# A change to a kernel

A Trainium2 kernel in Tile. Each change is traced through the code before it is run; then its result is given, and at the end why.

## The inputs

From the reference program:

~~~python
D_MODEL = 1024
BATCH = 1
SEQ = 128
DEPTH = 2
DEC_BATCH = 1
DEC_SEQ = 256
PAST_LEN = 128
GRID_W = 64
Q_BLOCK = 128
ROPE_BASE = 10000.0
EPS = 1e-6
N_BRANCH = 4
BRANCH_DIM = 256
RWKV_HEADS = 4
RWKV_HEAD_DIM = 64
RWKV_DIM = RWKV_HEADS * RWKV_HEAD_DIM
RWKV_DECAY_RANK = 64
RWKV_ICLR_RANK = 64
RWKV_GATE_RANK = 128
RWKV_GN_EPS = 64e-5
MLA_HEADS = 4
MLA_NOPE = 64
MLA_ROPE = 32
MLA_VDIM = 64
MLA_Q_RANK = 256
MLA_KV_RANK = 128
GQA_HEADS = 4
GQA_KV_HEADS = 2
GQA_HEAD_DIM = 64
NA_HEADS = 4
NA_HEAD_DIM = 64
NA_DIM = NA_HEADS * NA_HEAD_DIM
NA_WIN_H = 8
NA_WIN_W = 16
FFN_DIM = ((8 * D_MODEL + 3 * 256 - 1) // (3 * 256)) * 256
IN_WIDTHS = (RWKV_DIM, RWKV_DIM, RWKV_DIM, 2 * RWKV_DECAY_RANK, 2 * RWKV_ICLR_RANK, RWKV_GATE_RANK,
             MLA_Q_RANK, MLA_KV_RANK, MLA_ROPE,
             GQA_HEADS * GQA_HEAD_DIM, GQA_KV_HEADS * GQA_HEAD_DIM, GQA_KV_HEADS * GQA_HEAD_DIM,
             NA_DIM, NA_DIM, NA_DIM,
             N_BRANCH * D_MODEL)
~~~

The reference program's inputs, by name, type and shape:

~~~text
x_prompt: float32 [1, 128, 1024]
x_sample: float32 [1, 256, 1024]
c: float32 [1, 1024]
state_rwkv: float32 [1, 2, 2, 4, 64, 64]
cache_mla_ckv: float32 [1, 2, 128, 128]
cache_mla_kpe: float32 [1, 2, 128, 32]
cache_gqa_k: float32 [1, 2, 128, 2, 64]
cache_gqa_v: float32 [1, 2, 128, 2, 64]
cache_na_k: float32 [1, 2, 128, 4, 64]
cache_na_v: float32 [1, 2, 128, 4, 64]
c_ctx: float32 [1024]
w_mod: float32 [2, 1024, 6144]
b_mod: float32 [2, 6144]
norm_mix_pre: float32 [2, 1024]
norm_mix_post: float32 [2, 1024]
norm_ffn_pre: float32 [2, 1024]
norm_ffn_post: float32 [2, 1024]
w_in: float32 [2, 1024, 6944]
rwkv_w0: float32 [2, 2, 256]
rwkv_w2: float32 [2, 2, 64, 256]
rwkv_a0: float32 [2, 2, 256]
rwkv_a2: float32 [2, 2, 64, 256]
rwkv_g2: float32 [2, 128, 256]
rwkv_k_k: float32 [2, 256]
rwkv_k_a: float32 [2, 256]
rwkv_r_k: float32 [2, 4, 64]
rwkv_ln_g: float32 [2, 256]
rwkv_ln_b: float32 [2, 256]
mla_q_norm: float32 [2, 256]
mla_w_uq: float32 [2, 256, 384]
mla_kv_norm: float32 [2, 128]
mla_w_ukv: float32 [2, 128, 512]
gqa_q_norm: float32 [2, 64]
gqa_k_norm: float32 [2, 64]
na_rel_bias: float32 [2, 4, 15, 31]
w_branch: float32 [2, 4, 256, 1024]
w_out: float32 [2, 1024, 1024]
ffn_w_gate: float32 [2, 1024, 2816]
ffn_w_up: float32 [2, 1024, 2816]
ffn_w_down: float32 [2, 2816, 1024]
~~~

## The kernel

This version passes the check below. Parts that the changes do not touch are left out, as marked.

~~~python
import math
from contextlib import ExitStack
import numpy as np
import concourse.bass as bass
import concourse.tile as tile
from concourse import mybir
F32 = mybir.dt.float32
F32R = mybir.dt.float32r
I32 = mybir.dt.int32
AF = mybir.ActivationFunctionType
OP = mybir.AluOpType
AX = mybir.AxisListType
PSUM = bass.MemoryType.PSUM
DRAM = bass.MemoryType.DRAM
L = 2
D = 1024
KD = 8
NP = 128
NL = 256
NT = NP + NL
FM = 22
# ... lines 22 to 29 stand in the diff
        "wlo": r(768, 896), "alo": r(896, 1024), "glo": r(1024, 1152),
        "k0": r(256, 384), "k1": r(384, 512), "r0": r(0, 128), "r1": r(128, 256),
        "va": np.concatenate([r(512, 768), r(1536, 1568)]),
        "vb": np.concatenate([r(1952, 2080), r(2592, 2848)]),
        "cq0": r(1152, 1280), "cq1": r(1280, 1408), "ckv": r(1408, 1536),
        "gq0": np.concatenate([r(1568, 1632), r(1696, 1760)]),
        "gq1": np.concatenate([r(1632, 1696), r(1760, 1824)]),
        "gk": r(1824, 1952),
        "nq0": r(2080, 2208), "nq1": r(2208, 2336), "nk0": r(2336, 2464), "nk1": r(2464, 2592),
# ... lines 39 to 43 left out
COLS = _cols()
# ... lines 45 to 47 left out
def layer_plan(l):
    out = []
    def gemm(kind, what, nk, width):
        for k, n in _split_k(nk, width):
            out.append((kind, l, what, k, n, width))
# ... lines 53 to 64 stand in the diff
        if i == 8:
            for n in ("cq0", "cq1", "ckv"):
# ... lines 67 to 73 stand in the diff
                out.append(("br", l, (b, m // 2), 0, 2, 256))
    for m in range(8):
        gemm("out", m, KD, 128)
# ... lines 77 to 84 stand in the diff
def whole_plan():
# ... lines 86 to 99 stand in the diff
        if b == BR_C:
            a = a.reshape(4, 64, D)[[0, 2, 1, 3]].reshape(256, D)
        a = a[:, h * 256:(h + 1) * 256].reshape(2, 128, 2, 128).transpose(1, 2, 0, 3)
    else:
        src = {"out": "w_out", "gate": "ffn_w_gate", "up": "ffn_w_up", "down": "ffn_w_down"}[kind]
        a = _tile_rows(w[src][l], k, n)[:, :, what * 128:(what + 1) * 128]
    return a.reshape(128, -1)
C_IDENT, C_PERM, C_COSG, C_SING, C_ROPEM, C_KPE = 0, 128, 256, 512, 768, 1024
# ... lines 108 to 110 left out
def constants():
# ... lines 112 to 121 left out
    cg, sg = tables(64)
# ... lines 123 to 143 left out
    c0 = np.clip(q - 8, 0, 48)
# ... lines 145 to 160 left out
V_BMOD, V_NPRE, V_NPOST, V_FPRE, V_FPOST = 0, 48, 56, 64, 72
V_W0, V_A0, V_KK, V_KA, V_RK, V_QN, V_KVN, V_GQ, V_GK = 80, 84, 88, 90, 92, 94, 96, 97, 98
NVEC = 100
# ... lines 164 to 167 left out
def host_arrays(w):
    def fm(a):
        return a.reshape(-1, 128).T
    vec, small, cache, state, kpe, ckv = [], [], [], [], [], []
    for l in range(L):
# ... lines 173 to 204 left out
        c[:, K_NV:K_NV + 256] = w["cache_na_v"][0, l].reshape(128, 256)
        cache.append(c)
        ckv.append(w["cache_mla_ckv"][0, l].T)
        kpe.append(w["cache_mla_kpe"][0, l].T)
        st = w["state_rwkv"][0, l].reshape(2, 2, 2, 64, 64)
        state.append(st.transpose(2, 4, 1, 0, 3).reshape(128, 256))
    x = np.concatenate([w["x_prompt"][0], w["x_sample"][0]], 0)
    cc = np.zeros((128, KD, 32), np.float32)
    cc[:, :, 0] = fm(w["c_ctx"])
# ... lines 214 to 219 stand in the diff
        "kpe": np.stack(kpe), "ckv": np.stack(ckv), "state": np.stack(state),
        "ln": np.concatenate([w["rwkv_ln_g"], w["rwkv_ln_b"]], 1),
        "relb": w["na_rel_bias"].reshape(L, 4 * 465),
        "const": constants(),
        "eye": solve_identity(),
    }
OUTS = {
    "y": (128, KD, NT), "state_o": (L, 2, 128, 2, 64), "ckv_o": (L, 128, 128), "kpe_o": (L, 128, 32),
    "gk_o": (L, 128, 128), "gv_o": (L, 128, 128), "nk_o": (L, 2, 128, 128), "nv_o": (L, 128, 256),
}
def build(tc, I, O):
    nc = tc.nc
    es = ExitStack()
    ent = es.enter_context
# ... lines 234 to 240 stand in the diff
    def dap(t, off, ap):
        return bass.AP(tensor=t.tensor, offset=t.offset + off, ap=ap)
    def bank(tag, bufs, name="bank"):
        return PS.tile([128, 512], F32, name=name, tag=tag, bufs=bufs)
    def bk_mm():
        return bank("mm", 2)
    def bk_md():
        return bank("md", 1)
# ... lines 249 to 252 left out
    flip = [0]
    def bk_rw(which=None):
        if which is None:
            flip[0] ^= 1
# ... lines 257 to 263 stand in the diff
    PLAN = whole_plan()
    offs = np.concatenate([[0], np.cumsum([128 * u[4] * u[5] for u in PLAN])]).tolist()
    RB, HB = 3, 4
    st = {"fetched": 0, "ptr": 0}
    raws, halves, raw_done = {}, {}, set()
    def fetch():
        while st["fetched"] < len(PLAN):
            i = st["fetched"]
            if i >= RB and i - RB not in raw_done:
                break
            n = PLAN[i][4] * PLAN[i][5]
            r = PP.tile([128, 1024], F32, name="raw", tag="raw", bufs=RB)
            nc.scalar.dma_start(r[:, :n], dap(I["w"], offs[i], [[n, 128], [1, n]]))
            raws[i] = r
            st["fetched"] += 1
# ... lines 279 to 290 left out
    def split_to(n):
        while hst["split"] < min(n, len(HALVES)):
# ... lines 293 to 297 left out
            sl = slice(k * wd, (k + nk) * wd)
# ... lines 299 to 310 left out
    def take_half(i):
        h = hst["used"]
# ... lines 313 to 315 left out
        hst["used"] += 1
        return halves.pop(h), HALVES[h]
    def next_unit(key):
        i = st["ptr"]
# ... lines 320 to 328 stand in the diff
        p = {}
        p["vec"] = PP.tile([128, NVEC], F32, name="vec", tag="vec", bufs=2)
        dma(p["vec"], I["vec"][l])
        p["small"] = PP.tile([128, NSMALL], F32, name="small", tag="small")
        dma(p["small"], I["small"][l])
        p["cache"] = PP.tile([128, NCACHE], F32, name="cache", tag="cache")
        dma(p["cache"], I["cache"][l])
        p["ln"] = PP.tile([128, 512], F32, name="ln", tag="ln")
        dma(p["ln"], dap(I["ln"][l], 0, [[0, 128], [1, 512]]))
        v = p["vec"]
        p["half"] = PP.tile([128, 8], F32, name="half", tag="half", bufs=2)
        V.tensor_scalar(p["half"], v[:, V_W0:V_W0 + 8], 0.5, None, op0=OP.mult)
        p["ka1"] = PP.tile([128, 4], F32, name="ka1", tag="ka1", bufs=2)
# ... lines 342 to 351 stand in the diff
            V.tensor_mul(t, y, y)
            V.scalar_tensor_tensor(t, t, -0.5, x, op0=OP.mult, op1=OP.mult)
            V.scalar_tensor_tensor(y, t, 1.5, y, op0=OP.add, op1=OP.mult)
    def small_tile(n, key, bufs=6):
        t = PP.tile([128, 32], F32, name="tiny", tag="tiny_" + key, bufs=bufs)
        return t[:, :n]
    def rstd_of(ps, n, eps, key="m"):
        x, y, t = small_tile(n, key), small_tile(n, key + "y", 2), small_tile(n, key)
        V.tensor_scalar(x, ps, eps, None, op0=OP.add)
        newton(x, y, t)
# ... lines 362 to 406 stand in the diff
        q = PP.tile([128, 8, 2], F32, name="Q", tag="Q", bufs=2)
        V.tensor_mul(q, m[:, o + 16:o + 24, :], v[:, c:c + 8, None].to_broadcast([128, 8, 2]))
        return q
    def sq_tile():
        return PP.tile([128, NT], F32, name="sq", tag="sq", bufs=2)
    def sum_sq(ps, sq, m, n):
        for t in range(3):
# ... lines 414 to 451 stand in the diff
        nk = len(xs)
        k = 0
        while k < nk:
            u = next_unit(key)
            assert PLAN[u][3] == k
            left = PLAN[u][4]
            while left:
                (hi, lo), (_, _, hn, _) = take_half(u)
                for j in range(hn):
                    wh, wl = hi[:, j * 128:(j + 1) * 128], lo[:, j * 128:(j + 1) * 128]
                    xh, xl = xs[k]
                    T.matmul(ps[:, :n], wh, xh, start=(k == 0), stop=False)
                    T.matmul(ps[:, :n], wh, xl, start=False, stop=False)
                    T.matmul(ps[:, :n], wl, xh, start=False, stop=(k == nk - 1))
                    k += 1
                    yield
                left -= hn
        evac(ps)
    def gemm_tok(key, xs, width, evac):
        ps = [bk_mm(), bk_mm(), bk_md()]
        k = 0
        while k < KD:
            u = next_unit(key)
            left = PLAN[u][4]
            while left:
                (hi, lo), (_, _, hn, _) = take_half(u)
                for j in range(hn):
                    wh, wl = hi[:, j * width:(j + 1) * width], lo[:, j * width:(j + 1) * width]
                    for t in range(3):
                        xh, xl = (a[:, t * 128:(t + 1) * 128] for a in xs[k])
                        T.matmul(ps[t][:, :width], xh, wh, start=(k == 0), stop=False)
                        T.matmul(ps[t][:, :width], xh, wl, start=False, stop=False)
                        T.matmul(ps[t][:, :width], xl, wh, start=False, stop=(k == KD - 1))
                    k += 1
# ... lines 486 to 491 stand in the diff
        def advance(i):
# ... lines 493 to 499 stand in the diff
            if callable(q):
                n = 0
                while not q():
                    for i in range(len(sides)):
                        advance(i)
                    n += 1
                    assert n < 5000, "a side never gets ready"
                continue
            for i in range(len(sides)):
                wait[i] -= 1
                if wait[i] <= 0:
                    advance(i)
        while len(done) < len(sides):
            for i in range(len(sides)):
# ... lines 514 to 519 stand in the diff
        def zt(tag):
            return M.tile([128, NT], F32, name=tag, tag=tag)
        vA = M.tile([128, 3, 288], F32, name="vA", tag="v4")
        vB = M.tile([128, 3, 384], F32, name="vB")
        vd = PD.tile([2, NT, 256], F32, name="vd", tag="vd", bufs=2)
        gates, brs = {}, {}
        ztags = {"wlo": "zw", "alo": "za", "glo": "zg", "k0": "z0", "r0": "z1", "k1": "z2", "r1": "z3",
                 "nq0": "z4", "nq1": "z5", "nk0": "z6", "nk1": "z7", "gq0": "z8", "gq1": "z9", "gk": "z10",
                 "cq0": "z4", "cq1": "z6"}
        def z_evac(name):
            def f(ps):
                if name == "ckv":
                    Z[name] = M.tile([128, 512], F32, name="ck")
                    dma(Z[name][:, NT:], I["ckv"][l])
                    S.activation(Z[name][:, :NT], ps[:, :NT], AF.Copy)
                    return
                Z[name] = zt(ztags[name])
                if name == "wlo":
                    S.activation(Z[name], ps[:, :NT], AF.Tanh)
                elif name == "glo":
                    S.activation(Z[name], ps[:, :NT], AF.Tanh, scale=0.5)
                    V.tensor_scalar(Z[name], Z[name], 0.5, 0.5, op0=OP.mult, op1=OP.add)
                elif name in ("nq0", "nq1"):
                    S.activation(Z[name][:, 0:NP], ps[:, 0:NP], AF.Copy)
                    S.activation(rev(Z[name][:, NP:NT]), blocks(ps[:, NP:NT]), AF.Copy)
                else:
                    S.activation(Z[name], ps[:, :NT], AF.Copy)
            return f
# ... lines 548 to 551 left out
        def va_evac(ps):
# ... lines 553 to 557 left out
        def vb_evac(ps):
            for t in range(3):
                S.activation(vB[:, t, :], ps[t][:, :384], AF.Copy)
            dma(O["gv_o"][l], vB[:, 0, 0:128])
            dma(O["nv_o"][l], vB[:, 0, 128:384])
            Z["vb"] = vB
        def gate_evac(b, m):
            def f(ps):
                gates[b, m] = M.tile([128, NT], F32, name="gate", tag="gate", bufs=LAG + 2)
                S.activation(gates[b, m], ps[:, :NT], AF.Tanh, scale=0.5)
# ... lines 568 to 593 stand in the diff
                    if merged is None:
                        merged = merged_of()
                        mref.append(merged)
                    hi, lo = take_half(next_unit(("br", l, (b, m1 // 2))))[0]
                    for m in (m1 - 1, m1):
                        ps = bk_mm()
                        for k in range(2):
                            o = (m % 2) * 256 + k * 128
                            xh, xl = brs[b, k][:, 0, :], brs[b, k][:, 1, :]
                            T.matmul(ps[:, :NT], hi[:, o:o + 128], xh, start=(k == 0), stop=False)
                            T.matmul(ps[:, :NT], hi[:, o:o + 128], xl, start=False, stop=False)
                            T.matmul(ps[:, :NT], lo[:, o:o + 128], xh, start=False, stop=(k == 1))
                            yield
                        gt = gates.pop((b, m))
                        if b == GATE_ORDER[0]:
                            V.scalar_tensor_tensor(merged[:, m, :], gt, 1.0, ps[:, :NT], op0=OP.add, op1=OP.mult)
                        else:
                            V.scalar_tensor_tensor(gt, gt, 1.0, ps[:, :NT], op0=OP.add, op1=OP.mult)
                            (G if m % 2 else V).tensor_add(merged[:, m, :], merged[:, m, :], gt)
                    if m1 == 7:
                        ready.add(("used", b))
        def out_tile(b, k):
            tag = "brX" if b in (BR_D, BR_B) else "brY"
            brs[b, k] = M.tile([128, 2, NT], F32R, name=tag, tag=tag, bufs=2)
            return brs[b, k]
        def hi_lo(dst, ps):
            S.activation(dst[:, 0, :], ps, AF.Copy)
            V.tensor_sub(dst[:, 1, :], ps, dst[:, 0, :].bitcast(F32))
# ... lines 622 to 630 left out
        def attention(b, scale, prep, q_of, k_of, v_of, bias_of=None):
            for pr in range(2):
# ... lines 633 to 650 left out
                def soft(unit, ps):
# ... lines 652 to 659 left out
                    S.activation(e[:, 256:384], ps[:, 256:384], AF.Copy, scale=scale)
                    mx, nb, sm, rc = (small_tile(1, "a") for _ in range(4))
                    V.reduce_max(mx, e, axis=AX.X)
                    V.tensor_scalar(nb, mx, -1.0, None, op0=OP.mult)
                    S.activation(e, e, AF.Exp, bias=nb, accum_out=sm)
                    V.reciprocal(rc, sm)
                    V.tensor_scalar(e, e, rc, None, op0=OP.mult)
                    return e
                def transp(unit, e):
# ... lines 669 to 676 stand in the diff
                def pv(unit, pt):
                    par, qb = unit
                    n = 1 if qb < 0 else 3
                    c = 0 if qb < 0 else 128 + qb * 128
# ... lines 681 to 712 left out
        def side_attention():
            yield from attention_d()
            yield from attention_c()
            yield from attention_b()
        def attention_d():
            yield from wait_z("nq0", "nk0")
            bts = {}
            def prep(pr):
                yield from wait_z(f"nq{pr}", f"nk{pr}")
# ... lines 722 to 733 left out
                yield from wait_z("vb")
# ... lines 735 to 746 left out
        def head_norm(names, gains):
            ps = bk_at()
            n = len(names)
            for i, nm in enumerate(names):
                sq = sq_tile()
                S.activation(sq, Z[nm], AF.Square)
                for t in range(3):
                    c = (i * 3 + t) * 2
                    T.matmul(ps[:, c:c + 2], sq[:, t * 128:(t + 1) * 128], ones(5, 2), start=True, stop=True)
                yield 2
            r = rstd_of(ps[:, 0:6 * n], 6 * n, 1e-6, "a")
            yield 3
# ... lines 759 to 768 stand in the diff
        def attention_c():
            yield from wait_z("gq0", "gq1", "gk")
            yield from head_norm(["gq0", "gq1", "gk"], [V_GQ, V_GQ, V_GK])
            dma(O["gk_o"][l], Z["gk"][:, 0:128])
            for nm in ("gk", "gq0", "gq1"):
                z = Z[nm][:, NP:NT]
                pb = bk_at()
                T.matmul(pb[:, 0:NL], cst[:, C_PERM:C_PERM + 128], z, start=True, stop=True)
# ... lines 777 to 793 left out
        def attention_b():
            yield from wait_z("va")
# ... lines 796 to 808 left out
            yield from wait_z("cq0", "cq1", "ckv")
# ... lines 810 to 818 left out
            for i, nm in enumerate(("cq0", "cq1")):
                sq = sq_tile()
# ... lines 821 to 825 left out
            sq = sq_tile()
# ... lines 827 to 831 left out
            pb = bk_at()
# ... lines 833 to 836 left out
            pb = bk_at()
# ... lines 838 to 877 left out
                h = pr * 2 + par
                return vm[:, j, h * 64:h * 64 + 64]
            yield from attention(BR_B, 96 ** -0.5, prep, q_of, k_of, v_of)
# ... lines 881 to 886 stand in the diff
        def chunk(g, d, i):
            if d == 0:
                return (4 + i) if g == 0 else i
# ... lines 890 to 896 left out
        def rwkv_pair(pr):
            def e4(shape, name):
                return M.tile(shape, F32, name=name, tag="e4", bufs=4)
            def t6(name):
                return M.tile([128, 2, 12, 64], F32, name=name, tag="t6", bufs=4)
            def flat(t, d):
                return t[:, d, :]
            yield from wait_z("wlo", "alo", f"k{pr}")
# ... lines 905 to 915 left out
            sq = sq_tile()
            S.activation(sq, kk, AF.Square)
            ps = bk_rw()
            for t in range(3):
                T.matmul(ps[:, 2 * t:2 * t + 2], sq[:, t * 128:(t + 1) * 128], ones(3, 2), start=True, stop=True)
            yield 2
            r = rstd_of(ps[:, 0:6], 6, 1e-12, "w")
            cx = e4([128, 2, NT], "cx")
            mask = cst[:, C_SCAN:C_SCAN + NT]
            V.tensor_tensor_scan(cx[:, 0, :], lw[:, 0, 0:384], mask, 0.0, op0=OP.add, op1=OP.mult)
            V.tensor_tensor_scan(cx[:, 1, ::-1], lw[:, 1, 385:1:-1], mask, 0.0, op0=OP.add, op1=OP.mult)
# ... lines 927 to 935 stand in the diff
            ei = e4([128, 2, NT], "ei")
            S.activation(ei, lwv, AF.Exp, scale=-1.0)
            S.activation(lwv, lwv, AF.Exp)
            S.activation(cx, cx, AF.Exp)
            yield 3
            gs = M.tile([128, 24], F32, name="gs", tag="gs", bufs=2)
# ... lines 942 to 958 left out
            yield from wait_z(f"r{pr}")
            bk_ = t6("BK")
# ... lines 961 to 966 left out
            rr = Z[f"r{pr}"]
# ... lines 968 to 972 left out
            for d in range(2):
# ... lines 974 to 976 left out
                S.activation(a[:, d, :], ps[:, :NT], AF.Tanh, scale=0.5,
                             bias=half[:, 4 + d * 2 + pr:4 + d * 2 + pr + 1])
# ... lines 979 to 995 left out
            amf, btf = (t.rearrange("p d c j -> p (d c) j") for t in (am, bt))
            for bi in range(3):
                ps = bk_rw().rearrange("p (c j) -> p c j", j=64)
                for s in range(8):
                    d, c = divmod(bi * 8 + s, 12)
                    for par in range(2):
                        rows = slice(par * 64, par * 64 + 64)
                        T.matmul(ps[rows, s, :], bk_[rows, d, c, :], kr_[rows, d, c, :], start=True, stop=True)
                V.tensor_mul(amf[:, bi * 8:bi * 8 + 8, :], ps, msk)
                yield 2
            bd = PD.tile([48, 32, 32], F32, name="bd", tag="bd", bufs=2)
            for par in range(2):
                dma(bd[par * 24:par * 24 + 24].rearrange("s r c -> r s c"), amf[par * 64:par * 64 + 32, :, 0:32])
            bm = e4([96, 32, 32], "bm")
            for h in range(2):
                dma(bm[h * 48:h * 48 + 48], bd)
# ... lines 1012 to 1025 stand in the diff
            if pr == 0:
                vr = e4([128, 3, 256], "vr")
                for t in range(3):
                    ps = bk_rw()
                    T.matmul(ps[:, 0:256], cst[:, C_FLIP:C_FLIP + 128], vA[:, 2 - t, 0:256], start=True, stop=True)
                    S.activation(vr[:, t, :], ps[:, 0:256], AF.Copy)
                dma(vd[1].rearrange("(t p) v -> p t v", p=128), vr)
            for par in range(2):
                rows = slice(par * 64 + 32, par * 64 + 64)
# ... lines 1035 to 1057 left out
            sS = M.tile([128, 4, 64], F32, name="S", tag="S", bufs=2)
# ... lines 1059 to 1063 left out
            for i in range(8):
# ... lines 1065 to 1069 left out
                for idx in range(n):
                    g, d = IDX[idx]
                    c = chunk(g, d, i)
                    for par in range(2):
                        rows = slice(par * 64, par * 64 + 64)
# ... lines 1075 to 1083 left out
                for idx in range(n):
                    g, d = IDX[idx]
                    c = chunk(g, d, i)
                    for par in range(2):
                        rows = slice(par * 64, par * 64 + 32)
# ... lines 1089 to 1093 left out
                for idx in range(n):
                    g, d = IDX[idx]
                    c = chunk(g, d, i)
                    for par in range(2):
                        rows = slice(par * 64, par * 64 + 64)
                        T.matmul(sp[rows, idx, :], bt[rows, d, c, :], uv[rows, s0 + idx, :], start=True, stop=True)
                for idx in range(n):
                    g, d = IDX[idx]
                    c = chunk(g, d, i)
                    for par in range(2):
                        hi = slice(par * 64, par * 64 + 32)
                        lo = slice(par * 64 + 32, par * 64 + 64)
                        T.matmul(ry[lo, idx, :], am[hi, d, c, 32:64], uv[hi, s0 + idx, :], start=False, stop=True,
                                 skip_group_check=True)
                sn = M.tile([128, 4, 64], F32, name="S", tag="S", bufs=2)
# ... lines 1109 to 1115 left out
                if i in (3, 7):
                    for par in range(2):
                        rows = slice(par * 64 + 32, par * 64 + 64)
# ... lines 1119 to 1125 left out
            yf = e4([128, 3, 128], "yf")
# ... lines 1127 to 1137 left out
            yield from wait_z("glo")
# ... lines 1139 to 1161 left out
            V.tensor_mul(yf, yf, lng[:, None, :].to_broadcast([128, 3, 128]))
            V.tensor_add(yf, yf, lnb[:, None, :].to_broadcast([128, 3, 128]))
            V.tensor_mul(v6(vv), v6(vv), b6(bsum))
            V.tensor_add(yf, yf, vv)
            yield 2
            pg = bk_rw()
# ... lines 1168 to 1183 stand in the diff
            h = PP.tile([128, 2, NT], F32R, name="hk", tag="hk", bufs=8)
            S.activation(h[:, 0, :], merged[:, k, :], AF.Copy, scale=0.5)
            V.scalar_tensor_tensor(h[:, 1, :], merged[:, k, :], 0.5, h[:, 0, :].bitcast(F32),
                                   op0=OP.mult, op1=OP.subtract)
            ms.append((h[:, 0, :], h[:, 1, :]))
        return ms
    def drive(gen):
        for _ in gen:
            pass
    def out_gemm(kind, l, xs, q, work, ztag):
        ps2 = bk_rw()
        mg = []
        pend = []
        def evac(m):
            def f(ps):
                sq = sq_tile()
# ... lines 1200 to 1206 left out
        for m in range(8):
            i = 0
            for _ in gemm((kind, l, m), xs, evac(m)):
                i += 1
                if i == 4 and pend:
                    sq, mm = pend.pop()
                    sum_sq(ps2, sq, mm, 8)
# ... lines 1214 to 1229 stand in the diff
            hs = pre_norm(x, ps, a, b, M)
            xd = PD.tile([128, KD, NT], F32, name="xd", tag="xd", bufs=2)
            dma(xd, x)
            def merged_of():
                return PP.tile([128, KD, NT], F32, name="merged", tag="xm")
            ms = mixer(l, x, xd, hs, M, merged_of)
# ... lines 1236 to 1247 stand in the diff
                    gp = {}
                    def keep(ps, gp=gp):
                        gp["g"] = ps
                    yield from gemm(("gate", l, m), hs, keep)
                    th = M.tile([128, NT], F32, name="th", tag="th", bufs=2)
                    S.activation(th, gp["g"][:, :NT], AF.Tanh, scale=0.5)
                    V.scalar_tensor_tensor(th, th, 1.0, gp["g"][:, :NT], op0=OP.add, op1=OP.mult)
                    yield from gemm(("up", l, m), hs, keep)
                    V.scalar_tensor_tensor(th, th, 0.5, gp["g"][:, :NT], op0=OP.mult, op1=OP.mult)
                    h = M.tile([128, 2, NT], F32R, name=f"hid{m}", tag=f"hid{m}")
# ... lines 1258 to 1269 stand in the diff
    from concourse.bass_utils import run_bass_kernel_spmd as _run
    w = {k: np.asarray(v) for k, v in inputs.items()}
    arrays = {"in_" + k: np.ascontiguousarray(a) for k, a in host_arrays(w).items()}
    nc = _bacc.Bacc("TRN2", target_bir_lowering=False, num_devices=1)
    I = {k[3:]: nc.dram_tensor(k, a.shape, mybir.dt.from_np(a.dtype), kind="ExternalInput").ap()
         for k, a in arrays.items()}
    O = {k: nc.dram_tensor("out_" + k, s, F32, kind="ExternalOutput").ap() for k, s in OUTS.items()}
# ... lines 1277 to 1281 left out
    so = r["state_o"].reshape(L, 2, 2, 64, 2, 64)
    so = so.transpose(0, 4, 1, 2, 5, 3).reshape(1, L, 2, 4, 64, 64)
# ... lines 1284 to 1290 left out
~~~

## The check

Each version is built for the chip and then run in the instruction-level simulator with its race detector on. The run must end, and the outputs must be finite and agree with the reference within bounds. A version can fail by a data race, a semaphore race, a deadlock, NaN or inf, wrong values, a read of memory that it has not written, or a refusal by the build. The simulator fills memory that was never written with NaN and refuses most reads of bytes that still belong to an earlier tile. Tile gives a tile its slot at its first write; tiles of one tag take their slots in the order in which the code first writes them, while other ready work may be reordered; a deadlock over slots is found when the kernel is built. The race detector takes semaphore waits and drains, with what follows from them, as order. Queue order serves between TensorE's matmuls and transposes, except in the row-tile case below; on another engine it does not order a compute instruction's write after an earlier compute instruction's read, whatever the distance. It also counts as data races, when nothing orders them, two engines on one PSUM bank and 32-partition quadrant, reads included; two matmuls from different row tiles of one tiling mode into one bank and quadrant; and two Pool instructions in which different Q7 cores both read or both write the same 16 partitions, the cores being counted from each operand's start partition. A wait on an engine's compute instruction covers its earlier compute instructions. Most reads of SBUF or PSUM bytes last written under another tensor's name are refused, padding included.

## Change 1, to the kernel above

~~~diff
--- before.py
+++ after.py
@@ -22,8 +22,12 @@
 SPANS = ((0, NP), (NP, NT))
 GROUP_COLS = ((0, 128, 0), (128, 384, 1))
 BR_D, BR_C, BR_B, BR_A = 3, 2, 1, 0
+KORD = (0, 1, 4, 5, 2, 3, 6, 7)
 GATE_ORDER = (BR_D, BR_C, BR_B, BR_A)
 LAG = 2
+PACE_RW, PACE_AT = 1.2, 1.3
+Z_ORDER = ("nq0", "nk0", "vb", "nq1", "nk1", "wlo", "alo", "k0", "r0", "va", "k1", "r1",
+           "gq0", "gq1", "gk", "glo")
 def _cols():
     r = np.arange
     z = {
@@ -53,12 +57,8 @@
     def z(name):
         gemm("z", name, KD, len(COLS[name]))
     def mod(ll, sg, i):
-        out.append(("mod", ll, (sg, i % 2), i // 2, 1, 1024))
-    if l == 0:
-        for i in range(16):
-            mod(0, 0, i)
-    for n in ("wlo", "alo", "k0", "r0", "va", "k1", "r1", "glo",
-              "nq0", "nk0", "nq1", "nk1", "vb", "gq0", "gq1", "gk"):
+        out.append(("mod", ll, (sg, i // 8), i % 8, 1, 1024))
+    for n in Z_ORDER:
         z(n)
     tiles = [(b, m) for b in GATE_ORDER for m in range(8)]
     for i in range(len(tiles) + LAG):
@@ -67,7 +67,8 @@
                 z(n)
         if i < len(tiles):
             z("gate%d_%d" % tiles[i])
-            mod(l, 1 + i // 16, i % 16)
+            if l == 0:
+                mod(l, 1 + i // 16, i % 16)
         if i >= LAG:
             b, m = tiles[i - LAG]
             if m % 2 == 1:
@@ -77,8 +78,6 @@
     for m in range(FM):
         gemm("gate", m, KD, 128)
         gemm("up", m, KD, 128)
-        if l == 0 and m < 16:
-            mod(1, 0, m)
     for m in range(8):
         gemm("down", m, FM, 128)
     return out
@@ -86,14 +85,16 @@
     return layer_plan(0) + layer_plan(1)
 def _tile_rows(w, k, n):
     return w[k * 128:(k + n) * 128].reshape(n, 128, -1).transpose(1, 0, 2)
+def mod_unit(w, l, sg, half, k):
+    a = w["w_mod"][l][k * 128:(k + 1) * 128, sg * 2048:(sg + 1) * 2048]
+    return a.reshape(128, 4, 512)[:, :, half * 256:(half + 1) * 256].reshape(128, 1024)
 def unit_data(w, u):
     kind, l, what, k, n, width = u
     if kind == "z":
-        a = _tile_rows(w["w_in"][l], k, n)[:, :, COLS[what]]
+        ks = np.concatenate([KORD[i] * 128 + np.arange(128) for i in range(k, k + n)])
+        a = w["w_in"][l][np.ix_(ks, COLS[what])].reshape(n, 128, -1).transpose(1, 0, 2)
     elif kind == "mod":
-        sg, half = what
-        a = w["w_mod"][l][k * 128:(k + 1) * 128, sg * 2048:(sg + 1) * 2048]
-        a = a.reshape(128, 4, 512)[:, :, half * 256:(half + 1) * 256]
+        a = mod_unit(w, l, *what, k)
     elif kind == "br":
         b, h = what
         a = w["w_branch"][l, b]
@@ -214,6 +215,8 @@
     cc[:, :, 1] = fm(w["c"][0])
     return {
         "w": np.concatenate([unit_data(w, u).reshape(-1) for u in whole_plan()]),
+        "wm0": np.stack([mod_unit(w, 0, 0, i // 8, i % 8) for i in range(16)]),
+        "wm1": w["w_mod"][1].T.reshape(48, 128, D),
         "x": x.T.reshape(KD, 128, NT).transpose(1, 0, 2),
         "c": cc,
         "vec": np.stack(vec), "small": np.stack(small), "cache": np.stack(cache),
@@ -234,7 +237,6 @@
     PP = ent(tc.tile_pool(name="keep", bufs=1))
     PS = ent(tc.tile_pool(name="psum", bufs=1, space=PSUM))
     PD = ent(tc.tile_pool(name="dram", bufs=1, space=DRAM))
-    ent(tc.manual_schedule())
     V, S, G, T = nc.vector, nc.scalar, nc.gpsimd, nc.tensor
     def dma(out, in_):
         return nc.sync.dma_start(out, in_)
@@ -257,7 +259,6 @@
             which = "AB"[flip[0]]
         return bank("rw" + which, 1)
     cst = PP.tile([128, NCONST], F32, name="cst")
-    dma(cst, I["const"])
     ident = cst[:, C_IDENT:C_IDENT + 128]
     def ones(i, n=1):
         return cst[:, C_ONES + i:C_ONES + i + n]
@@ -320,9 +321,7 @@
         assert PLAN[i][:3] == key, (PLAN[i], key)
         st["ptr"] += 1
         return i
-    fetch()
     cs = PP.tile([128, KD, 32], F32, name="cs")
-    dma(cs, I["c"])
     MOD = {}
     PAR = {}
     def load_params(l):
@@ -342,10 +341,6 @@
         V.tensor_scalar(p["ka1"][:, 0:2], v[:, V_KA:V_KA + 2], -1.0, 1.0, op0=OP.mult, op1=OP.add)
         V.tensor_scalar(p["ka1"][:, 2:4], v[:, V_RK:V_RK + 2], 0.5, None, op0=OP.mult)
         PAR[l] = p
-    cth = PP.tile([128, NT], F32, name="sq", tag="sq", bufs=2)[:, :KD * 32].rearrange("p (k c) -> p k c", k=KD)
-    S.activation(cth, cs, AF.Tanh, scale=0.5)
-    V.scalar_tensor_tensor(cs, cth, 1.0, cs, op0=OP.add, op1=OP.mult)
-    V.tensor_scalar(cs, cs, 0.5, None, op0=OP.mult)
     def newton(x, y, t):
         V.tensor_scalar(y.bitcast(I32), x.bitcast(I32), -0.5, 1597463007.0, op0=OP.mult, op1=OP.add)
         for _ in range(3):
@@ -362,45 +357,55 @@
         return y
     def bcast_rows(out, r3):
         for t in range(3):
-            T.matmul(out[:, t * 128:(t + 1) * 128], r3[:, t:t + 1].to_broadcast([128, 128]), ident,
-                     start=True, stop=True)
+            T.transpose(out[:, t * 128:(t + 1) * 128], r3[:, t:t + 1].to_broadcast([128, 128]), ident)
     mod_ps = {}
+    def mod_mm(ps, raw, half, k):
+        for j in range(4):
+            T.matmul(ps[32 * j:32 * j + 32, half * 256:(half + 1) * 256], cs[:, k, :],
+                     raw[:, j * 256:(j + 1) * 256], start=(k == 0), stop=(k == 7))
     def mod_step(l, sg, i):
-        u = next_unit(("mod", l, (sg, i % 2)))
+        half, k = i // 8, i % 8
+        u = next_unit(("mod", l, (sg, half)))
         assert u < st["fetched"], ("mod not fetched", PLAN[u])
-        k, half = i // 2, i % 2
         if i == 0:
             mod_ps[l, sg] = bk_md()
-        ps = mod_ps[l, sg]
-        for j in range(4):
-            T.matmul(ps[32 * j:32 * j + 32, half * 256:(half + 1) * 256], cs[:, k, :],
-                     raws[u][:, j * 256:(j + 1) * 256], start=(i == 0), stop=(i == 15),
-                     skip_group_check=True)
+        mod_mm(mod_ps[l, sg], raws[u], half, k)
         del raws[u]
         raw_done.add(u)
         fetch()
-        if i == 15:
-            mod_finish(l, sg)
-    def mod_finish(l, sg):
+        if k == 7:
+            mod_finish(l, sg, half)
+    def mod_tile(l):
         if l not in MOD:
             MOD[l] = PP.tile([128, 48, 2], F32, name="MOD", tag="MOD", bufs=2)
-        mt = PP.tile([128, 512], F32, name="mt", tag="mt")
-        S.activation(mt, mod_ps[l, sg], AF.Copy)
+        return MOD[l]
+    def mod_finish(l, sg, half):
+        md = mod_tile(l)
+        mt = PP.tile([128, 256], F32, name="mt", tag="mt")
+        S.activation(mt, mod_ps[l, sg][:, half * 256:(half + 1) * 256], AF.Copy)
         ps = bk_mm()
-        for t in range(4):
-            T.matmul(ps[:, t * 128:(t + 1) * 128], mt[:, t * 128:(t + 1) * 128], ident, start=True, stop=True)
+        for t in range(2):
+            T.transpose(ps[:, t * 128:(t + 1) * 128], mt[:, t * 128:(t + 1) * 128], ident)
         b = PAR[l]["vec"][:, V_BMOD + sg * 16:V_BMOD + sg * 16 + 16]
-        V.tensor_add(MOD[l][:, sg * 16:sg * 16 + 16, :].rearrange("p (j t) g -> p j t g", j=4),
-                     ps.rearrange("p (t j g) -> p j t g", t=4, j=4)[:, :, :, 0:2],
-                     b.rearrange("p (j t) -> p j t", j=4)[:, :, :, None].to_broadcast([128, 4, 4, 2]))
+        sl = slice(half * 2, half * 2 + 2)
+        V.tensor_add(md[:, sg * 16:sg * 16 + 16, :].rearrange("p (j t) g -> p j t g", j=4)[:, :, sl],
+                     ps[:, 0:256].rearrange("p (t j g) -> p j t g", t=2, j=4)[:, :, :, 0:2],
+                     b.rearrange("p (j t) -> p j t", j=4)[:, :, sl, None].to_broadcast([128, 4, 2, 2]))
+    def mod_vector(l, t, cb, acc, raw, junk):
+        for g in range(2):
+            V.scalar_tensor_tensor(junk, raw, 1.0, cb[:, g, :], op0=OP.mult, op1=OP.mult,
+                                   accum_out=acc[:, t, g:g + 1])
     def scales(l, which):
         v, m, o = PAR[l]["vec"], MOD[l], which * 24
         def bc(c):
             return v[:, c:c + 8, None].to_broadcast([128, 8, 2])
         a = PP.tile([128, 8, 2], F32, name="A", tag="A", bufs=2)
-        V.scalar_tensor_tensor(a, m[:, o + 8:o + 16, :], 1.0, bc(V_FPRE if which else V_NPRE),
-                               op0=OP.add, op1=OP.mult)
-        return a, m[:, o:o + 8, :]
+        gain = bc(V_FPRE if which else V_NPRE)
+        for sl in (((0, 2), (4, 6)), ((2, 4), (6, 8))):
+            for k0, k1 in sl:
+                V.scalar_tensor_tensor(a[:, k0:k1, :], m[:, o + 8 + k0:o + 8 + k1, :], 1.0, gain[:, k0:k1, :],
+                                       op0=OP.add, op1=OP.mult)
+        return (lambda k, g: a[:, k, g:g + 1]), (lambda k, g: m[:, o + k, g:g + 1])
     def post_scale(l, which):
         v, m, o = PAR[l]["vec"], MOD[l], which * 24
         c = V_FPOST if which else V_NPOST
@@ -414,38 +419,34 @@
             T.matmul(ps[:, t:t + 1], sq[:, t * 128:(t + 1) * 128], ones(0), start=(m == 0 and t == 0),
                      stop=(m == n - 1 and t == 2), skip_group_check=True)
     def pre_norm(x, ps, a, b, work):
-        xa = []
-        for k in range(KD):
-            t = work.tile([128, NT], F32, name=f"xa{k}", tag=f"z{k}")
-            for g, (c0, c1) in enumerate(SPANS):
-                S.activation(t[:, c0:c1], x[:, k, c0:c1], AF.Copy, scale=a[:, k, g:g + 1])
-            xa.append(t)
         r = rstd_of(ps[:, 0:3], 3, 1e-6)
         rb = bk_rw()
         bcast_rows(rb, r)
-        out = []
-        for k in range(KD):
-            V.tensor_mul(xa[k], xa[k], rb[:, :NT])
+        out = {}
+        for i, k in enumerate(KORD):
+            u = work.tile([128, NT], F32, name=f"u{k}", tag=f"z{k}")
+            V.tensor_mul(u, x[:, k, :], rb[:, :NT])
+            for g, (c0, c1) in enumerate(SPANS):
+                S.activation(u[:, c0:c1], u[:, c0:c1], AF.Identity, scale=a(k, g), bias=b(k, g))
             h = PP.tile([128, 2, NT], F32R, name="hk", tag="hk", bufs=8)
-            for g, (c0, c1) in enumerate(SPANS):
-                S.activation(h[:, 0, c0:c1], xa[k][:, c0:c1], AF.Identity, bias=b[:, k, g:g + 1])
-            for g, (c0, c1) in enumerate(SPANS):
-                V.scalar_tensor_tensor(h[:, 1, c0:c1], xa[k][:, c0:c1], b[:, k, g:g + 1],
-                                       h[:, 0, c0:c1].bitcast(F32), op0=OP.add, op1=OP.subtract)
-            out.append((h[:, 0, :], h[:, 1, :]))
+            V.tensor_copy(h[:, 0, :], u)
+            (G if i % 3 == 2 else V).tensor_sub(h[:, 1, :], u, h[:, 0, :].bitcast(F32))
+            out[k] = (h[:, 0, :], h[:, 1, :])
         return out
-    def post_norm(x, mg, ps, stats=True):
+    def post_norm(x, mg, ps, work, tags, stats=True):
         r = rstd_of(ps[:, 0:3], 3, 1e-6)
         rb = bk_rw()
         bcast_rows(rb, r)
         ps2 = bk_rw() if stats else None
         for m in range(8):
             V.tensor_mul(mg[m], mg[m], rb[:, :NT])
-            V.tensor_add(x[:, m, :], x[:, m, :], mg[m])
+            (G if m % 2 else V).tensor_add(x[:, m, :], x[:, m, :], mg[m])
             if stats:
-                sq = sq_tile()
+                sq = work.tile([128, NT], F32, name="sqp", tag=tags[m % len(tags)])
                 S.activation(sq, x[:, m, :], AF.Square)
                 sum_sq(ps2, sq, m, 8)
+            else:
+                dma(O["y"][:, m, :], x[:, m, :])
         return ps2
     def gemm(key, xs, evac, n=NT):
         ps = bk_mm()
@@ -486,6 +487,14 @@
                     yield
                 left -= hn
         evac(ps)
+    def paced(gen, f):
+        due = 0.0
+        for w in gen:
+            due += f * (w or 1)
+            n = int(due)
+            due -= n
+            for _ in range(1):
+                yield max(n, 0)
     def run(main, sides):
         wait = [0] * len(sides)
         done = set()
@@ -493,7 +502,7 @@
             if i in done:
                 return
             try:
-                wait[i] = next(sides[i]) or 1
+                wait[i] = next(sides[i])
             except StopIteration:
                 done.add(i)
         for q in main:
@@ -514,6 +523,7 @@
                 advance(i)
     def mixer(l, x, xspill, hs, M, merged_of):
         p = PAR[l]
+        hz = [hs[k] for k in KORD]
         vec, small, cache, half, ka1 = p["vec"], p["small"], p["cache"], p["half"], p["ka1"]
         ready = set()
         Z = {}
@@ -568,26 +578,24 @@
             return f
         mref = []
         def main():
-            for n in ("wlo", "alo", "k0", "r0"):
-                yield from gemm(("z", l, n), hs, z_evac(n))
-            yield from gemm_tok(("z", l, "va"), hs, 288, va_evac)
-            for n in ("k1", "r1", "glo", "nq0", "nk0", "nq1", "nk1"):
-                yield from gemm(("z", l, n), hs, z_evac(n))
-            yield from gemm_tok(("z", l, "vb"), hs, 384, vb_evac)
-            for n in ("gq0", "gq1", "gk"):
-                yield from gemm(("z", l, n), hs, z_evac(n))
+            for n in Z_ORDER:
+                if n in ("va", "vb"):
+                    yield from gemm_tok(("z", l, n), hz, len(COLS[n]), va_evac if n == "va" else vb_evac)
+                else:
+                    yield from gemm(("z", l, n), hz, z_evac(n))
             tiles = [(b, m) for b in GATE_ORDER for m in range(8)]
             bw = {}
             merged = None
             for i in range(len(tiles) + LAG):
                 if i == 8:
                     for n in ("cq0", "cq1", "ckv"):
-                        yield from gemm(("z", l, n), hs, z_evac(n))
+                        yield from gemm(("z", l, n), hz, z_evac(n))
                 if i < len(tiles):
                     b, m = tiles[i]
-                    yield from gemm(("z", l, "gate%d_%d" % (b, m)), hs, gate_evac(b, m))
-                    mod_step(l, 1 + i // 16, i % 16)
-                    yield
+                    yield from gemm(("z", l, "gate%d_%d" % (b, m)), hz, gate_evac(b, m))
+                    if l == 0:
+                        mod_step(l, 1 + i // 16, i % 16)
+                        yield
                 if i >= LAG and (i - LAG) % 2:
                     b, m1 = tiles[i - LAG]
                     yield lambda: b in ready
@@ -669,8 +677,7 @@
                     n = 1 if unit[1] < 0 else 3
                     ps = bk_at()
                     for j in range(n):
-                        T.matmul(ps[:, j * 128:(j + 1) * 128], e[:, j * 128:(j + 1) * 128], ident,
-                                 start=True, stop=True)
+                        T.transpose(ps[:, j * 128:(j + 1) * 128], e[:, j * 128:(j + 1) * 128], ident)
                     pt = M.tile([128, NT], F32, name="pt", tag="pt", bufs=2)
                     S.activation(pt[:, :n * 128], ps[:, :n * 128], AF.Copy)
                     return pt
@@ -759,10 +766,8 @@
             for i, nm in enumerate(names):
                 pb = bk_at()
                 for t in range(3):
-                    for par in range(2):
-                        c = (i * 3 + t) * 2 + par
-                        T.matmul(pb[par * 64:par * 64 + 64, t * 128:(t + 1) * 128],
-                                 r[:, c:c + 1].to_broadcast([128, 64]), ident, start=True, stop=True)
+                    c = (i * 3 + t) * 2
+                    T.transpose(pb[:, t * 128:(t + 1) * 128], r[:, c:c + 2, None].to_broadcast([128, 2, 64]), ident)
                 V.scalar_tensor_tensor(Z[nm], Z[nm], vec[:, gains[i]:gains[i] + 1], pb[:, :NT],
                                        op0=OP.mult, op1=OP.mult)
                 yield 2
@@ -881,6 +886,14 @@
         def side_rwkv():
             for pr in range(2):
                 yield from rwkv_pair(pr)
+            while ("used", BR_C) not in ready:
+                yield 1
+            for pr in range(2):
+                pt_ = bk_rw()
+                for t in range(3):
+                    T.transpose(pt_[:, t * 128:(t + 1) * 128], Z[f"r{pr}"][:, t * 128:(t + 1) * 128], ident)
+                hi_lo(out_tile(BR_A, pr), pt_[:, :NT])
+                yield 2
             ready.add(BR_A)
         CDEC = -0.5 * math.exp(-0.5)
         IDX = ((0, 0), (0, 1), (1, 0), (1, 1))
@@ -927,9 +940,7 @@
             yield 2
             ps = bk_rw()
             for t in range(3):
-                for par in range(2):
-                    T.matmul(ps[par * 64:par * 64 + 64, t * 128:(t + 1) * 128],
-                             r[:, 2 * t + par:2 * t + par + 1].to_broadcast([128, 64]), ident, start=True, stop=True)
+                T.transpose(ps[:, t * 128:(t + 1) * 128], r[:, 2 * t:2 * t + 2, None].to_broadcast([128, 2, 64]), ident)
             V.tensor_mul(kk, kk, ps[:, :NT])
             lwv = lw[:, :, 1:385]
             V.tensor_add(lwv, lwv, cx)
@@ -1012,14 +1023,18 @@
             q = e4([96, 16, 32], "q")
             dma(q.rearrange("p a b -> p (a b)"), I["eye"])
             for bi in range(3):
-                ps = bk_rw().rearrange("p (c j) -> p c j", j=64)
-                for s in range(8):
-                    d, c = divmod(bi * 8 + s, 12)
-                    for par in range(2):
-                        rows = slice(par * 64, par * 64 + 64)
-                        T.matmul(ps[rows, s, :], bk_[rows, d, c, :], cst[rows, C_IDENT + par * 64:C_IDENT + par * 64 + 64],
-                                 start=True, stop=True)
-                S.activation(btf[:, bi * 8:bi * 8 + 8, :], ps, AF.Copy)
+                ps = bk_rw().rearrange("p (s q j) -> p s q j", q=2, j=64)
+                for s in range(4):
+                    d, c = divmod(bi * 8 + s * 2, 12)
+                    T.transpose(ps[:, s].rearrange("p q j -> p (q j)"), bk_[:, d, c:c + 2, :], ident)
+                out = btf[:, bi * 8:bi * 8 + 8, :].rearrange("p (s t) j -> p s t j", t=2)
+                for par in range(2):
+                    for s in range(2):
+                        o, i = out[par * 64:par * 64 + 64, :, s], ps[s * 64:s * 64 + 64, :, par]
+                        if par:
+                            V.tensor_copy(o, i)
+                        else:
+                            S.activation(o, i, AF.Copy)
                 yield 3
             uv = M.tile([128, 24, 64], F32, name="UV", tag="t6", bufs=4)
             yield from wait_z("va")
@@ -1168,16 +1183,9 @@
             for t in range(3):
                 T.matmul(pg[:, t * 128:(t + 1) * 128], Z["glo"][:, t * 128:(t + 1) * 128],
                          small[:, S_G2 + pr * 128:S_G2 + (pr + 1) * 128], start=True, stop=True)
-            V.tensor_mul(yf, yf, pg[:, :NT].rearrange("p (t v) -> p t v", t=3))
+            V.tensor_mul(rr, yf.rearrange("p t v -> p (t v)"), pg[:, :NT])
             yield 2
-            pt_ = bk_rw()
-            for t in range(3):
-                T.matmul(pt_[:, t * 128:(t + 1) * 128], yf[:, t, :], ident, start=True, stop=True)
-            while ("used", BR_C) not in ready:
-                yield 1
-            hi_lo(out_tile(BR_A, pr), pt_[:, :NT])
-            yield 2
-        run(main(), [side_rwkv(), side_attention()])
+        run(main(), [paced(side_rwkv(), PACE_RW), paced(side_attention(), PACE_AT)])
         merged = mref[0]
         ms = []
         for k in range(KD):
@@ -1214,16 +1222,33 @@
         sq, mm = pend.pop()
         sum_sq(ps2, sq, mm, 8)
         return mg, ps2
-    load_params(0)
+    dma(cs, I["c"])
     x = PP.tile([128, KD, NT], F32, name="xm", tag="xm")
     dma(x, I["x"])
-    ps = bk_rw()
-    for k in range(KD):
-        sq = sq_tile()
-        S.activation(sq, x[:, k, :], AF.Square)
-        sum_sq(ps, sq, k, 8)
-    for i in range(16):
-        mod_step(0, 0, i)
+    cth = PP.tile([128, NT], F32, name="sq", tag="sq", bufs=2)[:, :KD * 32].rearrange("p (k c) -> p k c", k=KD)
+    S.activation(cth, cs, AF.Tanh, scale=0.5)
+    V.scalar_tensor_tensor(cs, cth, 1.0, cs, op0=OP.add, op1=OP.mult)
+    V.tensor_scalar(cs, cs, 0.5, None, op0=OP.mult)
+    csd = PD.tile([2, D], F32, name="csd")
+    with tc.tile_pool(name="start", bufs=1) as M:
+        wm = [M.tile([128, 1024], F32, name=f"wm{i}") for i in range(16)]
+        for i in range(16):
+            (nc.scalar if i % 2 else nc.sync).dma_start(wm[i], I["wm0"][i])
+        dma(cst, I["const"])
+        load_params(0)
+        fetch()
+        ps = bk_rw()
+        for k in range(KD):
+            sq = sq_tile()
+            S.activation(sq, x[:, k, :], AF.Square)
+            sum_sq(ps, sq, k, 8)
+        mod_ps[0, 0] = bk_md()
+        for i in range(16):
+            mod_mm(mod_ps[0, 0], wm[i], i // 8, i % 8)
+            if i % 8 == 7:
+                mod_finish(0, 0, i // 8)
+    for g in range(2):
+        dma(csd[g].rearrange("(k p) -> p k", p=128), cs[:, :, g])
     for l in range(L):
         with tc.tile_pool(name=f"mix{l}", bufs=1) as M:
             a, b = scales(l, 0)
@@ -1236,12 +1261,28 @@
             x = PP.tile([128, KD, NT], F32, name="x", tag="xm")
             dma(x, xd)
             mg, ps = out_gemm("out", l, ms, post_scale(l, 0), M, "z")
-            ps = post_norm(x, mg, ps)
+            ps = post_norm(x, mg, ps, M, ("zw", "za", "zg", "z8"))
         with tc.tile_pool(name=f"ffn{l}", bufs=1) as M:
             a, b = scales(l, 1)
             hs = pre_norm(x, ps, a, b, M)
+            hs = [hs[k] for k in range(KD)]
             if l + 1 < L:
                 load_params(l + 1)
+                cb = M.tile([128, 2, D], F32, name="cb")
+                dma(cb, bass.AP(tensor=csd.tensor, offset=csd.offset, ap=[[0, 128], [D, 2], [1, D]]))
+                acc = M.tile([128, 48, 2], F32, name="acc")
+                todo = list(range(48))
+                def mod_some(n):
+                    for t in todo[:n]:
+                        raw = M.tile([128, D], F32, name="rawm", tag="rawm", bufs=3)
+                        dma(raw, I["wm1"][t])
+                        junk = M.tile([128, D], F32, name="junk", tag="junk")
+                        mod_vector(1, t, cb, acc, raw, junk)
+                        if t % 16 == 15:
+                            sl = slice(t - 15, t + 1)
+                            V.tensor_add(mod_tile(1)[:, sl, :], acc[:, sl, :],
+                                         PAR[1]["vec"][:, V_BMOD + t - 15:V_BMOD + t + 1, None].to_broadcast([128, 16, 2]))
+                    del todo[:n]
             hid = []
             def ffn_main():
                 for m in range(FM):
@@ -1258,12 +1299,11 @@
                     S.activation(h[:, 0, :], th, AF.Copy)
                     V.tensor_sub(h[:, 1, :], th, h[:, 0, :].bitcast(F32))
                     hid.append((h[:, 0, :], h[:, 1, :]))
-                    if l == 0 and m < 16:
-                        mod_step(1, 0, m)
+                    if l + 1 < L:
+                        mod_some(2 if m else 6)
             drive(ffn_main())
             mg, ps = out_gemm("down", l, hid, post_scale(l, 1), M, "z")
-            ps = post_norm(x, mg, ps, stats=(l + 1 < L))
-    dma(O["y"], x)
+            ps = post_norm(x, mg, ps, M, ("sq0", "sq1", "sq2", "sq3"), stats=(l + 1 < L))
     es.close()
 def kernel(**inputs):
     import concourse.bacc as _bacc
~~~

### Trace

1. Diff inventory, in order.
- Constants: `KORD`, pace factors, `Z_ORDER`.
- Plan: z units reordered; "mod" units remain only in layer 0's gate loop, keyed `(sg, i // 8)` with k = `i % 8`.
- Host: z rows permuted by `KORD`; new inputs `wm0` [16,128,1024] and `wm1` [48,128,1024].
- `tc.manual_schedule()` removed; the `cst` and `cs` loads move down.
- `bcast_rows`, softmax, `head_norm` and rwkv use `T.transpose` in place of identity matmuls.
- Mod: two halves in one `md` bank; `mt` is [128,256]; vector path `mod_vector` for layer 1.
- `scales` returns lambdas; `pre_norm` has new arithmetic; `post_norm` has new sq tags and Pool adds.
- `paced`, `run`: the `or 1` on `wait[i]` is gone.
- rwkv: `btf` is filled from 128x128 transposes; the result is parked in `rr` (tags z1/z3) and branch A is emitted at the end of `side_rwkv`.
- Start pool, `csd`, FFN tiles `cb`, `acc`, `rawm`, `junk`; y stored per m.

2. Plan against consumption. `layer_plan` and `main` both walk `Z_ORDER`, then the gates with `if l == 0` mods, cq0/cq1/ckv at i=8. `next_unit` asserts the key; `("mod", l, (sg, half))` matches `(sg, i // 8)`. The mod units of layer 1 disappear on both sides. Consistent. The three-deep `raws` ring keeps its alternation of gate unit and mod unit in layer 0; the split bookkeeping is left out.

3. KORD. Unit rows are `KORD[i]*128`, and `hz = [hs[k] for k in KORD]`, so step 2 of a GEMM pairs weight block 4 with h4. The FFN units keep natural order, and `hs = [hs[k] for k in range(KD)]` turns the dict into natural order. Sums agree.

4. Mod halves. Could the half-1 start destroy half 0? In `mod_mm`, k=0..7 of half 0 write columns 0:256 on quadrants j=0..3; `stop` falls at k=7 and `mod_finish(…, half 0)` follows. Half 1's k=0 has `start`, which by the Trainium skill's PSUM page clears bits over the bank and written quadrants, not data. Half 0 no longer accumulates, and its copy to `mt` is already traced, so Tile orders the PE write after that read. The four j share one row tile (K=128) and sit in different quadrants. Every partition of `mt` is written (4x32).

5. Indexing in `mod_finish`. Columns (t,j,g) with t=2, j=4, g=32; destination block j*4 + half*2 + t. Half 0 gives shifts 0,1,4,5 and scales 8,9,12,13. `mod_unit` takes the same 256 of each 512. `scales` slices (0,2),(4,6),(2,4),(6,8) together cover all eight. Right values.

6. Layer 1 modulation. `mod_some(2 if m else 6)`: 6 + 21*2 = 48, so all of `todo` is consumed. The adds occur at t=15, 31, 47, each after 16 accumulations, and fill MOD[1] 0..47 before `scales(1, 0)`. `wm1[t]` row p is output column t*128+p; `csd[g]` receives d = k*128+p from `cs[:, :, g]`; `cb` is [128,2,1024]. Is the sum right? Product with 1.0 and `cb`, accumulated along the free dim; the expected accumulate operation is add, a point the Trainium skill does not spell out for this form.

7. `csd` ordering. The store writes the DRAM tile and `cb` reads through `bass.AP(tensor=csd.tensor, …)`. Is this access seen by Tile? The AP names the tile's own tensor, over its full 2x1024 range, so the access history can tie it to both stores. The store's innermost step is 128 elements, one descriptor per element; 1024 of them over 16 engines is far below 65,535. Slow but legal.

8. Start block. `cst` is loaded before `ones` and `ident` are first used; `load_params(0)` precedes `PAR[0]["vec"]` in `mod_finish`; `cs` is loaded and passed through the tanh before `mod_mm`. The 16 `wm` tiles use 64 KiB per partition in a pool closed before mix0 opens. FFN additions are cb 8 KiB, rawm 12, junk 4, sq0-3 6, acc under 1, about 30 KiB; hid uses 22*3 KiB = 66. The keep-pool total cannot be formed from the printed lines.

9. `pre_norm`. u = x*rb on Vector, then two ACT spans with per-partition scale and bias, `tensor_copy` into F32R, and the low part from `u - h0`. Pool takes i=2 and i=5, all operands in SBUF starting at partition 0, so cores keep their own partitions. Does the copy round to F32R? The destination dtype is F32R and the low part is computed from the stored value, as with `hi_lo`; the printed lines give no contrary sign.

10. Broadcast transposes. `r[:, c:c + 2, None].to_broadcast([128, 2, 64])` has 128 columns (par,64); transposed, row par*64+j column p holds r[p, c+par], exactly the old two matmuls. fp32 in and fp32 PSUM out match. `bcast_rows` likewise.

11. `btf`. For bi=1, s=2: bi*8+4 = 12 gives d=1, c=0; every pair starts even, so c+1 never crosses 12. Transpose s yields ps[q*64+m, s, par, n] = bk_[par*64+n, d, c+q, m]. The copy takes `ps[s*64:…, :, par]` into `out[par*64:…, :, s]`, with loop s standing for q. That equals the former `ps[rows, s, :]`. ACT and Vector both read this bank: could they collide? The accesses are within one PSUM tile, and Tile serializes same-bank pairs of different engines.

12. `rr`. The product is written after pair pr's reads of `Z[r]`; Tile keeps that WAR. Ztags z1 and z3 belong only to r0/r1 in the printed mixer (u1/u3 are finished). The final transposes read `Z["r0"]`, `Z["r1"]` under the same tile. The wait for ("used", BR_C) precedes `out_tile(BR_A, pr)`, so the two brY slots are free of C's reads in program order.

13. Pacing. Even if `max(n,0)` were 0, `wait -= 1` would give -1 and the side would advance, no stall. In a callable wait, sides advance every round. D needs nq, nk, vb, all emitted before gates; B needs cq at i=8, before i=19; A waits for C's use, which main emits before asking for A. No circle.

14. Removal of manual scheduling. Can slots deadlock? At each visible new or changed tile (rawm, junk, mt, wm, sqp) the earlier tile's last access is traced before the next first write, so the oldest outstanding instruction can always proceed. For bk_rw in `post_norm`, ps is read by `rstd_of` before ps2, in the same bank, is first written. Closed for the printed tags.

15. `post_norm`. mg and x are in SBUF for Pool; sqp in the mix pool reuses zw/za/zg/z8, whose former tiles are past use. y is stored eight times, covering every m.

16. Weighing. No printed line yields a fault. The riskiest new access is `cb` through a hand-built AP on `csd`; the AP's `tensor=csd.tensor` closes it. Remaining doubts are unseen space totals and builder acceptance of the 3-D transpose inputs. The forecast is that the version will pass.

Verdict before the run: it passes the check (chance of passing: 76 in 100).

### Result

The version was refused by the build.

~~~text
AssertionError: matmul: the stationary operand (lhsT) lowers to [[32, 128], [1, 2], [0, 64]], which must be a [K, M] pattern with exactly one free dimension (got 3 dims including the partition dim); slice or rearrange lhsT so its free dims merge (the compiler back end: "RHS AP can only have one free dimension")
  line 505, in advance: wait[i] = next(sides[i])
  line 492, in paced: for w in gen:
  line 888, in side_rwkv: yield from rwkv_pair(pr)
  line 943, in rwkv_pair: T.transpose(ps[:, t * 128:(t + 1) * 128], r[:, 2 * t:2 * t + 2, None].to_broadcast([128, 2, 64]), ident)
~~~

## Trying a fix

The message refuses the stationary operand of the `T.transpose` in `rwkv_pair`: it lowers to [[32, 128], [1, 2], [0, 64]]. Step 32 is the row of a `tiny` tile, [1, 2] is `2 * t:2 * t + 2`, and [0, 64] is the broadcast. A step of 1 over 2 values and a step of 0 over 64 cannot merge, so two free dimensions remain where one is allowed. The change joined the two `par` matmuls into this call, and `head_norm` has the same slip. A repair must give each call one broadcast column: 64 copies of column `2 * t + par`, written to output rows `par * 64` onward. That keeps transposes and needs no new tile. The `bk_` pair in the `btf` loop has steps 64 and 1 over 2 and 64, which do merge; its operand is flattened explicitly.

~~~diff
--- before.py
+++ after.py
@@ -767,6 +767,8 @@
                 pb = bk_at()
                 for t in range(3):
-                    c = (i * 3 + t) * 2
-                    T.transpose(pb[:, t * 128:(t + 1) * 128], r[:, c:c + 2, None].to_broadcast([128, 2, 64]), ident)
+                    for par in range(2):
+                        c = (i * 3 + t) * 2 + par
+                        T.transpose(pb[par * 64:par * 64 + 64, t * 128:(t + 1) * 128],
+                                    r[:, c:c + 1].to_broadcast([128, 64]), ident)
                 V.scalar_tensor_tensor(Z[nm], Z[nm], vec[:, gains[i]:gains[i] + 1], pb[:, :NT],
                                        op0=OP.mult, op1=OP.mult)
@@ -941,5 +943,7 @@
             ps = bk_rw()
             for t in range(3):
-                T.transpose(ps[:, t * 128:(t + 1) * 128], r[:, 2 * t:2 * t + 2, None].to_broadcast([128, 2, 64]), ident)
+                for par in range(2):
+                    T.transpose(ps[par * 64:par * 64 + 64, t * 128:(t + 1) * 128],
+                                r[:, 2 * t + par:2 * t + par + 1].to_broadcast([128, 64]), ident)
             V.tensor_mul(kk, kk, ps[:, :NT])
             lwv = lw[:, :, 1:385]
@@ -1027,5 +1031,6 @@
                 for s in range(4):
                     d, c = divmod(bi * 8 + s * 2, 12)
-                    T.transpose(ps[:, s].rearrange("p q j -> p (q j)"), bk_[:, d, c:c + 2, :], ident)
+                    T.transpose(ps[:, s].rearrange("p q j -> p (q j)"),
+                                bk_[:, d, c:c + 2, :].rearrange("p q j -> p (q j)"), ident)
                 out = btf[:, bi * 8:bi * 8 + 8, :].rearrange("p (s t) j -> p s t j", t=2)
                 for par in range(2):
~~~

Each broadcast operand now has one free dimension of step 0, the form `bcast_rows` already uses, and the output halves are those of the old matmuls. Three transposes become six per bank; no tile or byte is added. The new risk is a transpose with 64 output rows starting at partition 64. A larger one is a second fault the refusal hid: a slot deadlock, the space total or a race, since the build stopped inside the first mixer. Chance of passing: 62 in 100.

The patched version was refused by the build.

~~~text
DOES NOT COMPILE: (Matmult: I-1015)Source Kernel "kernel:"File "kernel.py",line 946 [INTERNAL_ERROR] [NCC_IBIR151] PSUM partition on transpose matrix multiplication outputs must be 0, got partition 64 instead!
[cut]
~~~

### A second try, on top of the first

The first cause was right and its refusal is gone, but the patch fell short: it brought in the fault now shown. The compiler accepts a transpose's PSUM output only from partition 0 and got partition 64 at line 946. That is the split call of `rwkv_pair` at `par` = 1, whose output begins at row `par * 64` = 64. The split call in `head_norm` does the same. A transpose cannot take the pair as one stationary operand, nor write its second half alone. What is needed is 64 copies of one column landing at partition 64. The plain matmul against `ident` does that, and it is what the passing kernel had at both places. Copying the broadcast into a new 128-column tile would save the transpose, but would add SBUF space and a Vector step. Every other printed `T.transpose` writes from partition 0, so those stay.

~~~diff
--- before.py
+++ after.py
@@ -769,6 +769,6 @@
                     for par in range(2):
                         c = (i * 3 + t) * 2 + par
-                        T.transpose(pb[par * 64:par * 64 + 64, t * 128:(t + 1) * 128],
-                                    r[:, c:c + 1].to_broadcast([128, 64]), ident)
+                        T.matmul(pb[par * 64:par * 64 + 64, t * 128:(t + 1) * 128],
+                                 r[:, c:c + 1].to_broadcast([128, 64]), ident, start=True, stop=True)
                 V.scalar_tensor_tensor(Z[nm], Z[nm], vec[:, gains[i]:gains[i] + 1], pb[:, :NT],
                                        op0=OP.mult, op1=OP.mult)
@@ -944,6 +944,6 @@
             for t in range(3):
                 for par in range(2):
-                    T.transpose(ps[par * 64:par * 64 + 64, t * 128:(t + 1) * 128],
-                                r[:, 2 * t + par:2 * t + par + 1].to_broadcast([128, 64]), ident)
+                    T.matmul(ps[par * 64:par * 64 + 64, t * 128:(t + 1) * 128],
+                             r[:, 2 * t + par:2 * t + par + 1].to_broadcast([128, 64]), ident, start=True, stop=True)
             V.tensor_mul(kk, kk, ps[:, :NT])
             lwv = lw[:, :, 1:385]
~~~

Both calls become the matmuls of the passing kernel, whose outputs at partition 64 were accepted there, so this refusal closes. No tile is added. The last run got as far as the compiler, which suggests that the trace of the whole kernel, slots and space were accepted. What remains is a second compiler refusal, a race now that `tc.manual_schedule()` is gone, or wrong values from the new `btf` and layer 1 modulation paths, none of which has run yet. Chance of passing: 77 in 100.

The patched version passed the check.

The run confirms that one broadcast column per plain matmul builds and gives right values; it was not made on a chip. This cures the fault, giving up the transposes in `rwkv_pair` and `head_norm`. The first try's "must give each call one broadcast column" is false: a dense operand with one free dimension also serves, and a `sq_tile()` holds the 384 columns without added SBUF space.

## Why change 1 failed

The rule for the stationary operand comes from the first message: all its free dims must merge into one step and count. The second message adds that a transpose's PSUM output must start at partition 0. Before the change, each operand was one column repeated, a single free dim, and the half at output partition 64 came from a plain matmul, which may start there. The change made the operand [1, 2], [0, 64], which does not merge; the second message met a fault that the first try brought in, not one of change 1.

On a chip. The build refuses this version, so no program exists and nothing reaches a chip.

The trace in hindsight. Step 10 went wrong. It showed that the values match ("exactly the old two matmuls") and that "fp32 in and fp32 PSUM out match", but never wrote the operand as step and count pairs. The removed lines gave a hint: they looped over `par` so that each operand was one broadcast column. Step 16 named "builder acceptance of the 3-D transpose inputs" as a doubt and left it untested, so its "No printed line yields a fault" was false: the transpose lines in `rwkv_pair` and `head_norm` are printed in the diff.

Step 11's `bk_[:, d, c:c + 2, :]` is also three-dimensional in form, but its tile is `[128, 2, 12, 64]`, so two adjacent blocks of 64 merge to [1, 128]. The patched version flattens it explicitly and passes, which does not show whether the builder would have merged it unaided.

Step 6 closed on an "expected" accumulate operation without a ground for it; the patched version keeps that line and its values agree.

To carry over. When a matmul or transpose is given a broadcast or sliced stationary operand, write out its step and count pairs and check that the free dims merge into one; an inner step of 0 beneath an outer step of 1 does not merge. For a transpose, check also that its PSUM output starts at partition 0.
